# A change to a kernel

A Trainium2 kernel in raw Bass. Each change is traced through the code before it is run; then its result is given, and at the end why.

## The inputs

From the reference program:

~~~python
D_MODEL = 2048
BATCH = 1
SEQ = 256
DEPTH = 2
DEC_BATCH = 8
DEC_SEQ = 8
PAST_LEN = 2048
PAGE_SIZE = 128
N_EVEN = (DEPTH + 1) // 2
N_ODD = DEPTH // 2
NORM_EPS = 1e-5
NEG_INF = -1e30
SSD_INNER = D_MODEL
SSD_HEADDIM = 64
SSD_HEADS = SSD_INNER // SSD_HEADDIM
SSD_GROUPS = 4
SSD_STATE = 128
SSD_CONV = 4
SSD_CHUNK = 128
CONV_CH = SSD_INNER + 2 * SSD_GROUPS * SSD_STATE
SC_DIM = D_MODEL
SC_WIDTH = 3
EV_SPLITS = [SSD_INNER, CONV_CH, SSD_HEADS, SC_DIM, SC_DIM, SC_DIM, SC_DIM]
EV_IN = sum(EV_SPLITS)
EV_MIX = SSD_INNER + SC_DIM
ATT_HEADS = 16
KV_HEADS = 4
HEAD_DIM = 128
Q_PER_KV = ATT_HEADS // KV_HEADS
ATT_Q = ATT_HEADS * HEAD_DIM
ATT_KV = KV_HEADS * HEAD_DIM
ATT_IN = 2 * ATT_Q + 2 * ATT_KV
MOBA_BLOCK = 256
MOBA_TOPK = 3
MOBA_QCHUNK = 16
PAGES_PER_BLOCK = MOBA_BLOCK // PAGE_SIZE
N_MEM = 256
CA_HEADS = 4
CA_HEAD_DIM = 128
CA_W = CA_HEADS * CA_HEAD_DIM
kernel_name = 'hybrid_ssd_shortconv_moba_memxattn_step'
~~~

The reference program's inputs, by name, type and shape:

~~~text
x_prompt: float32 [1, 256, 2048]
x_sample: float32 [8, 8, 2048]
mem_prompt: float32 [1, 256, 2048]
cache_k: float32 [1, 160, 128, 4, 128]
cache_v: float32 [1, 160, 128, 4, 128]
page_table: int32 [8, 16]
state_conv: float32 [1, 8, 3, 3072]
state_ssm: float32 [1, 8, 32, 64, 128]
state_sc: float32 [1, 8, 2, 2048]
cache_mem_k: float32 [2, 8, 256, 4, 128]
cache_mem_v: float32 [2, 8, 256, 4, 128]
norm_mix_w: float32 [2, 2048]
norm_cross_w: float32 [2, 2048]
norm_mem_w: float32 [2, 2048]
final_norm_w: float32 [2048]
ev_w_in: float32 [1, 2048, 13344]
ev_conv_w: float32 [1, 4, 3072]
ev_conv_b: float32 [1, 3072]
ev_dt_bias: float32 [1, 32]
ev_a_log: float32 [1, 32]
ev_d_skip: float32 [1, 32]
ev_norm_w: float32 [1, 2048]
ev_sc_w: float32 [1, 3, 2048]
ev_w_out: float32 [1, 4096, 2048]
od_w_in: float32 [1, 2048, 5120]
od_w_out: float32 [1, 2048, 2048]
ca_w_q: float32 [2, 2048, 1024]
ca_w_kv: float32 [2, 2048, 1024]
ca_w_out: float32 [2, 512, 2048]
~~~

## The kernel

This version passes the check below. Parts that the changes do not touch are left out, as marked.

~~~python
from contextlib import ExitStack, contextmanager
import numpy as np
import concourse.bass as bass
from concourse import mybir
F32 = mybir.dt.float32
F32R = mybir.dt.float32r
I32 = mybir.dt.int32
ACT = mybir.ActivationFunctionType
ALU = mybir.AluOpType
AX = mybir.AxisListType
ds = bass.ds
D = 2048
KC = D // 128
TP = 256
NB, TS = 8, 8
TSA = NB * TS
T = TP + TSA
EPS = 1e-5
NEG = -1e30
SSD_HEADS, HD, GROUPS, NST = 32, 64, 4, 128
# ... lines 21 to 27 left out
NM, CAH = 256, 4
QSCALE = float(DH) ** -0.5
RAW, HI, AHEAD = 4, 3, 2
# ... lines 31 to 34 left out
VA_MIX, VA_CROSS, VA_FIN, VA_EV, VA_MEM, VA_N = 0, 32, 64, 80, 96, 128
VB_CW, VB_CB, VB_N = 0, 96, 120
VC_N = 48
def host_constants():
# ... lines 39 to 55 left out
    bi, hi, g, tok = row // 64, row // 32 % 2, row % 32 // TS, row % TS
# ... lines 57 to 71 left out
class Trunk:
    def __init__(self, nc, d):
        self.nc, self.d = nc, d
        self.src, self.through = [], []
        self.tile_bank, self.prior = [], []
        self.held = []
    def sems(self, label, names):
        made = {n: self.nc.alloc_semaphore(name=f"{label}_{n}") for n in names}
# ... lines 80 to 86 left out
    def at(self, name, kb, shape, dtype=F32):
        return self.nc.alloc_sbuf_tensor_at(name, shape, dtype, offset=BASE + int(kb * KB))
    def load(self, sp, n):
        if n >= RAW:
            sp.wait_ge(self.pe_tile, self.through[n - RAW])
        src, cols = self.src[n]
        sp.dma_start(self.w_raw[n % RAW][:].rearrange("p (k n) -> p k n", n=cols), src).then_inc(self.w_landed[n % RAW], 16)
    def high(self, act, n):
        act.wait_ge(self.w_landed[n % RAW], 16 * (n // RAW + 1))
        if n >= HI:
            act.wait_ge(self.pe_tile, self.through[n - HI])
        self.nc.scalar.activation(self.w_high[n % HI][:], self.w_raw[n % RAW][:], ACT.Copy).then_inc(self.w_hi, 1)
    def low(self, dve, n):
        dve.wait_ge(self.w_hi, n + 1)
        self.nc.vector.tensor_tensor(self.w_low[n % RAW][:], self.w_raw[n % RAW][:], self.w_high[n % HI][:].bitcast(F32),
                                     ALU.subtract).then_inc(self.w_lo, 1)
class Proj:
    def __init__(self, e, srcs, cols=128, ntok=T, banks=(0, 1, 2, 3)):
        self.e, self.ntok, self.slots = e, ntok, len(srcs)
        self.tps = cols // 128
        self.kch = KC // self.tps
        self.slot0, self.tile0 = len(e.src), len(e.tile_bank)
# ... lines 109 to 116 left out
    def bank(self, t):
        return self.e.bank[self.e.tile_bank[self.tile0 + t]]
    def parts(self, pe, t, rhs, ready=None):
        e, n, g = self.e, self.slot0 + t // self.tps, self.tile0 + t
        hi = e.w_high[n % HI][:].rearrange("p (k n) -> p k n", n=128 * self.tps)
        lo = e.w_low[n % RAW][:].rearrange("p (k n) -> p k n", n=128 * self.tps)
        cols = slice(128 * (t % self.tps), 128 * (t % self.tps) + 128)
        out = self.bank(t)[:, 0:self.ntok]
        if t % self.tps == 0:
            pe.wait_ge(e.w_hi, n + 1)
        if e.prior[g] is not None:
            pe.wait_ge(e.bank_free, e.prior[g] + 1)
# ... lines 129 to 134 left out
        if t % self.tps == 0:
            pe.wait_ge(e.w_lo, n + 1)
        for k in range(self.kch):
            m = e.nc.tensor.matmul(out, lo[:, k, cols], rhs(k)[0], start=False, stop=k == self.kch - 1)
            if k == self.kch - 1:
                m.then_inc(e.pe_tile, 1)
            yield
    def tile(self, pe, t, rhs, ready=None):
        for _ in self.parts(pe, t, rhs, ready):
            pass
# ... lines 145 to 148 left out
    def begin(self, pe, tiles, ks, rhs):
        e, n = self.e, self.slot0 + tiles[0] // self.tps
        pe.wait_ge(e.w_hi, n + 1)
        for t in tiles:
            if e.prior[self.tile0 + t] is not None:
                pe.wait_ge(e.bank_free, e.prior[self.tile0 + t] + 1)
            hi, out = self.halves(t)[0], self.bank(t)[:, 0:self.ntok]
# ... lines 156 to 158 left out
        pe.wait_ge(e.w_lo, n + 1)
        for t in tiles:
            lo, out = self.halves(t)[1], self.bank(t)[:, 0:self.ntok]
            for k in ks:
                e.nc.tensor.matmul(out, lo[:, k, :], rhs(k)[0], start=False, stop=False, skip_group_check=True)
    def end(self, pe, tiles, ks, rhs):
        e = self.e
        for t in tiles:
            (hi, lo), out = self.halves(t), self.bank(t)[:, 0:self.ntok]
            for k in ks:
                for w, x in ((hi, rhs(k)[0]), (hi, rhs(k)[1]), (lo, rhs(k)[0])):
                    m = e.nc.tensor.matmul(out, w[:, k, :], x, start=False, stop=k == ks[-1] and w is lo, skip_group_check=True)
# ... lines 171 to 176 stand in the diff
def wide_columns(w):
    wv = w.rearrange("(c p) n -> p c n", p=128)
    return [wv[:, :, 512 * j:512 * j + 512] for j in range(4)]
class Chain:
    def __init__(self, sem):
        self.sem, self.n = sem, 0
    def put(self, ins):
        ins.then_inc(self.sem, 1)
        self.n += 1
        return self.n
    def hold(self, eng, n=None):
        eng.wait_ge(self.sem, self.n if n is None else n)
class Fills:
    def __init__(self, e, s, banks):
        self.e, self.s, self.banks = e, s, banks
        self.items, self.nth, self.count = [], [], {"v": 0, "s": 0}
    def add(self, eng, parts, rows, width, out):
        self.items.append((eng, parts, rows, width, out))
        self.count[eng] += 1
        self.nth.append(self.count[eng])
        return len(self.items) - 1
    def out_of(self, eng, f):
        eng.wait_ge(self.s["out_" + self.items[f][0]], self.nth[f])
    def tensor(self, pe, f):
        nb = len(self.banks)
        _, parts, rows, _, _ = self.items[f]
        if f >= nb:
            self.out_of(pe, f - nb)
        for col, src, k, m in parts:
            t = self.e.nc.tensor.transpose(self.e.bank[self.banks[f % nb]][0:m, col:col + k], src, self.e.ident[0:k, 0:k])
        t.then_inc(self.s["turned"], 1)
    def copy(self, eng, f):
        who, _, rows, width, out = self.items[f]
        src = self.e.bank[self.banks[f % len(self.banks)]][0:rows, 0:width]
        if len(out.shape) == 3:
            src = src.rearrange("p (a b) -> p a b", a=out.shape[1])
        eng.wait_ge(self.s["turned"], f + 1)
        if who == "s":
            self.e.nc.scalar.activation(out, src, ACT.Copy).then_inc(self.s["out_s"], 1)
# ... lines 216 to 224 stand in the diff
        s = self.s = e.sems("open", self.SEMS)
# ... lines 226 to 238 stand in the diff
        self.crows = e.at("conv_rows", 188, [24, CONV_CH])
# ... lines 240 to 275 stand in the diff
        mem = d["mem_prompt"][0].rearrange("(t p) n -> p t n", p=128)
# ... lines 277 to 287 stand in the diff
               ("final_norm_w", 0, VA_FIN), ("ev_norm_w", 0, VA_EV),
               ("ev_conv_w", 1, VB_CW), ("ev_conv_b", 1, VB_CB), ("ev_sc_w", 2, 0)]
        for name, t, row in vec:
            a = d[name]
            if len(a.shape) > 1:
# ... lines 293 to 454 stand in the diff
        e, s = self.e, self.s
# ... lines 456 to 530 stand in the diff
    def __init__(self, e, p, opening):
        self.e, self.p, self.o = e, p, opening
        self.s = e.sems("conv", self.SEMS)
        self.pad = [e.at(f"conv_pad{i}", 182 + 1.375 * i, [128, self.PAD]) for i in range(2)]
        self.y = [e.at(f"conv_y{i}", 184.75 + 1.375 * i, [128, self.PAD]) for i in range(2)]
        self.chain = Chain(self.s["step"])
    def by_batch(self, a):
        return a[:, CW - 1 + TP:self.PAD].rearrange("p (b t) -> p b t", b=NB)
    def scalar(self, act, j):
        e, s, o, a = self.e, self.s, self.o, self.e.nc.scalar.activation
        if j < CCH:
# ... lines 542 to 547 left out
            a(self.by_batch(self.pad[j % 2])[:, :, 0:3], e.tail[:, j, 3:27].rearrange("p (b t) -> p b t", b=NB),
              ACT.Copy).then_inc(s["hist"], 1)
        if j:
# ... lines 551 to 556 left out
            a(e.tail[:, c, 3:27].rearrange("p (b t) -> p b t", b=NB), self.by_batch(self.pad[c % 2])[:, :, TS:TS + 3],
              ACT.Copy).then_inc(s["tails"], 1)
    def vector(self, dve, c):
# ... lines 560 to 569 left out
        v.tensor_tensor(self.by_batch(pad)[:, :, 3:11], p.bank(c)[:, TP:T].rearrange("p (b t) -> p b t", b=NB),
                        e.r[:, TP:T].rearrange("p (b t) -> p b t", b=NB), ALU.mult).then_inc(e.bank_free, 1)
        h.hold(dve)
        dve.wait_ge(e.bank_free, p.tile0 + c + 1)
        dve.wait_ge(s["hist"], c + 1)
# ... lines 575 to 586 left out
class ShortConv:
    PAD = SCW - 1 + TP + NB * (SCW - 1 + TS)
    SEMS = ["zeroed", "hist", "step", "conv_done", "tails", "gate", "made"]
    def __init__(self, e, p, opening):
        self.e, self.p, self.o = e, p, opening
        self.s = e.sems("sc", self.SEMS)
        self.t1 = e.at("sc_c", 182, [128, T])
        self.pad = e.at("sc_pad", 183.25, [128, self.PAD])
        self.y = e.at("sc_y", 184.625, [128, self.PAD])
        self.u = e.at("sc_u", 186, [128, T])
        self.t2 = e.at("sc_gate", 187.25, [128, T])
        self.chain = Chain(self.s["step"])
    def by_batch(self, a):
        return a[:, SCW - 1 + TP:self.PAD].rearrange("p (b t) -> p b t", b=NB)
    def hist(self, act, i):
        e = self.e
        e.nc.scalar.activation(self.by_batch(self.pad)[:, :, 0:2], e.sctail[:, i, 2:18].rearrange("p (b t) -> p b t", b=NB),
                               ACT.Copy).then_inc(self.s["hist"], 1)
# ... lines 605 to 632 left out
        bank, n = p.bank(t), self.PAD - SCW + 1
# ... lines 634 to 676 left out
class Scan:
# ... lines 678 to 680 left out
    SEMS = ["heads_in", "sel_in", "step", "exp_a", "minus_abs", "exped_u", "a_ready", "sums", "hi3", "lo3", "lo3_r", "dec_raw",
# ... lines 682 to 684 left out
    def __init__(self, e, opening, conv):
# ... lines 686 to 697 left out
        self.head = e.at("head_rows", 203.6875, [128, 2, SSD_HEADS])
# ... lines 699 to 709 left out
        self.xr, self.xd = e.at("scan_xr", 174, [128, 512]), e.at("scan_xd", 176, [128, 512])
# ... lines 711 to 742 left out
    def pool(self, pool):
        s, d = self.s, self.e.d
        pool.wait_ge(self.o.s["spilled"], 16)
        def load(q):
            pool.dma_start(self.s0[q % 4][:], group_rows(d["state_ssm"], self.ORDER[q % NB])[q // NB]).then_inc(self.s0_in[q % 4], 16)
# ... lines 748 to 876 left out
    def tensor(self, pe, kind, g, a):
# ... lines 878 to 943 left out
        if kind == "N":
# ... lines 945 to 958 left out
            for r in range(2):
                b = self.ORDER[2 * a + r]
                pe.wait_ge(s["s0t"], q + r + 1)
                for hh in range(8):
                    p0, c0 = 64 * (hh % 2), (hh // 2) * TSA + TS * b
# ... lines 964 to 1019 left out
    def vector(self, dve, kind, g, a):
        e, s, v, h = self.e, self.s, self.e.nc.vector, self.chain
        if kind == "A":
# ... lines 1023 to 1027 left out
            wide = lambda t: t[0:n, u, 8 * g:8 * g + 8].unsqueeze(2).to_broadcast([n, 8, HD])
# ... lines 1029 to 1035 left out
            v.tensor_tensor(by_head(self.xd), by_head(e.bank[self.XT]), wide(self.dtd), ALU.mult).then_inc(s["xr"], 1)
# ... lines 1037 to 1081 left out
    SEMS = ["silu", "gated", "first", "squared", "added", "sums", "var", "std", "rstd", "normed", "y_hi", "y_lo", "ysc_hi", "ysc_lo",
            "xt_in", "step"]
    def __init__(self, e, p, scan, sc):
        self.e, self.p, self.scan, self.sc = e, p, scan, sc
        self.s = e.sems("gate", self.SEMS)
        self.rg = e.at("group_r", 144, [128, GROUPS, T])
        self.z = [e.at(f"gate_z{i}", 149 + 1.25 * i, [128, T]) for i in range(2)]
        self.sq = e.at("gate_sq", 151.5, [128, T])
        self.acc = e.at("gate_sums", 152.75, [128, T])
        self.ysc_split = [e.at("ysc_hi", 184, [128, KC, T], F32R), e.at("ysc_lo", 154, [128, KC, T], F32R)]
        self.y_split = [e.at("y_hi", 84, [128, KC, T], F32R), e.at("y_lo", 124, [128, KC, T], F32R)]
# ... lines 1093 to 1151 left out
        e.nc.tensor.matmul(e.bank[6 + g % 2][:, 0:T], e.ones, self.acc[:], start=True, stop=True).then_inc(s["sums"], 1)
# ... lines 1153 to 1155 left out
        e.nc.vector.tensor_scalar(self.rg[:, g, :], e.bank[6 + g % 2][:, 0:T], 1.0 / 512, EPS, ALU.mult, ALU.add).then_inc(s["var"], 1)
# ... lines 1157 to 1182 left out
    SEMS = ["turned", "out_v", "out_s", "stored"]
    def __init__(self, e, scan, conv, sc):
        self.e, self.scan, self.conv, self.sc = e, scan, conv, sc
        self.s = e.sems("tails", self.SEMS)
        self.rows = [e.at(f"tail_rows{i}", 174 + 2 * i, [27, 512]) for i in range(4)]
        self.f = Fills(e, self.s, (3, 4, 5))
        self.count = CCH // 4 + KC // 4
        for i in range(self.count):
            src, c, n = (e.tail, 4 * i, 27) if i < 6 else (e.sctail, 4 * (i - 6), 18)
            self.f.add("s", [(128 * a, src[:, c + a, :], 128, n) for a in range(4)], n, 512, self.rows[i % 4][0:n, :])
    def tensor(self, pe, i):
        if i == 0:
            pe.wait_ge(self.scan.s["pst_out"], GROUPS)
            pe.wait_ge(self.scan.s["s0t"], NB * GROUPS)
            pe.wait_ge(self.conv.s["tails"], CCH)
            pe.wait_ge(self.sc.s["tails"], KC)
        if i < self.count:
            self.f.tensor(pe, i)
# ... lines 1201 to 1218 left out
    SEMS = ["squared", "added", "x_hi", "x_lo", "sums", "var", "std", "rstd"]
    def __init__(self, e, label, p, sq_kb, wcol=None, sums_bank=7):
        self.e, self.p, self.wcol, self.bank = e, p, wcol, sums_bank
        self.s = e.sems(label, self.SEMS)
        self.sq = [e.at(f"{label}_sq{i}", sq_kb + 1.25 * i, [128, T]) for i in range(2)]
        if wcol is not None:
            self.split = [e.at(f"{label}_x_hi", 104, [128, KC, T], F32R), e.at(f"{label}_x_lo", 184, [128, KC, T], F32R)]
# ... lines 1226 to 1255 left out
        e.nc.tensor.matmul(e.bank[self.bank][:, 0:T], e.ones, e.squares, start=True, stop=True).then_inc(s["sums"], 1)
# ... lines 1257 to 1259 left out
        e.nc.vector.tensor_scalar(e.r[:], e.bank[self.bank][:, 0:T], 1.0 / D, EPS, ALU.mult, ALU.add).then_inc(s["var"], 1)
# ... lines 1261 to 1436 left out
    def tensor(pe):
        for f, (parts, rows, _, _) in enumerate(fills):
            for name, value in arrivals.get(f, ()):
                pe.wait_ge(s[name], value)
            if f >= 8:
                pe.wait_ge(s[evac[f % 2]], (f - 8) // 2 + 1)
            for col, src, k, m in parts:
                t = nc.tensor.transpose(e.bank[f % 8][0:m, col:col + k], src, e.ident[0:k, 0:k])
            t.then_inc(s["turned"], 1)
# ... lines 1446 to 1463 left out
    SEMS = ["kr_in0", "kr_in1", "kr_in2", "vm_in", "v_in0", "v_in1", "v_in2", "turned", "turn_out", "zeroed", "q_out",
            "p_scores", "p_max", "p_exped", "p_recip", "p_probs", "scores", "negmax", "exped", "recips", "used", "o_rows", "o_turned",
            "tanh", "swish", "gated", "s_gated", "hi", "lo"]
    TN, PS, SS, OUT = (3, 4, 5), 2, 6, (7, 2)
    def __init__(self, e, layer, p_q, p_out, res_in, wcol):
        self.e, self.layer, self.p, self.po, self.rin = e, layer, p_q, p_out, res_in
# ... lines 1470 to 1482 left out
        self.split = [e.at(f"{L}_o_{p}", 140 + 5 * i, [128, CAH, T], F32R) for i, p in enumerate(("hi", "lo"))]
# ... lines 1484 to 1505 left out
        for b, at in enumerate((18, 18, 19, 19, 20, 20, 21, 22)):
# ... lines 1507 to 1516 left out
    def out_of(self, eng, key):
        eng.wait_ge(self.s["turn_out"], self.fill[key] + 1)
# ... lines 1519 to 1526 left out
        e, s, d, layer, m = self.e, self.s, self.e.d, self.layer, self.p.slot0
# ... lines 1528 to 1626 left out
        bank = e.bank[self.TN[self.fill[step] % 3]]
# ... lines 1628 to 1680 left out
        v.tensor_tensor(self.split[1][:, k, c], self.qt[:, k, c], self.split[0][:, k, c].bitcast(F32), ALU.subtract).then_inc(s["lo"], 1)
# ... lines 1682 to 1687 left out
        src = self.p.bank(t)[:, 0:T]
# ... lines 1689 to 1840 left out
class Moba:
    SEMS = ["tables_in", "table_in", "spilled", "xt_in", "rows_stored", "step", "tanh", "gated", "q_out",
            "turned", "turn_out", "scores", "own_scores", "biased", "own_biased", "biases", "exped", "recips", "v_used", "o_ready", "o_rows",
            "p_scores", "p_biased", "p_max", "p_exped", "p_recip", "p_probs", "g_hi", "g_lo", "gs_gated", "swish", "v_late0", "v_late1"]
# ... lines 1845 to 1891 left out
    def head(self, j):
        return [j - 11] if 11 <= j < 19 else [j - 15] if 23 <= j < 31 else []
    def heads_by(self, qr):
        return sum(len(self.head(j)) for j in range(len(self.order)) if 4 * j < qr)
# ... lines 1896 to 1929 left out
    def out_of(self, eng, key, f=0):
        eng.wait_ge(self.s["turn_out"], self.fill[key, f] + 1)
    def turned(self, eng, key, f=0):
# ... lines 1933 to 1942 left out
        src = e.d[f"cache_{kind}"][0].rearrange("n t h c -> n t (h c)")
# ... lines 1944 to 2006 left out
    def tensor(self, pe, step):
        e, s, nc, mm = self.e, self.s, self.e.nc, self.e.nc.tensor.matmul
        kind, U, a = step
        if kind == "rows":
# ... lines 2011 to 2013 left out
            src = self.kt[:, n, :] if n < 4 else self.vt[n % 2]
# ... lines 2015 to 2026 left out
        if kind == "S":
# ... lines 2028 to 2039 left out
            for j in range(4):
                bi, hi = divmod(j, 2)
# ... lines 2042 to 2056 left out
        if kind == "V":
# ... lines 2058 to 2060 left out
            if a < 4:
# ... lines 2062 to 2064 left out
                for g in range(4):
                    for j in range(4):
                        bi, hi = divmod(j, 2)
# ... lines 2068 to 2078 left out
            nc.tensor.transpose(self.turn_bank(pe, step)[:, 0:128], self.orows[:], e.ident).then_inc(s["turned"], 1)
# ... lines 2080 to 2097 left out
        if kind == "pO":
# ... lines 2099 to 2102 left out
            cs = slice(128 * (h // G4), 128 * (h // G4) + 128)
# ... lines 2104 to 2108 left out
        def bank(i=0):
            self.turned(act, step, i)
            return e.bank[self.TN[self.fill[step, i] % 3]]
# ... lines 2112 to 2214 left out
    def evacuate(self, dve, j):
# ... lines 2216 to 2218 left out
        src = p.bank(j)[:, 0:T]
# ... lines 2220 to 2279 left out
        bank, p = e.bank[self.SC], self.pp[n % self.CHUNKS][:]
# ... lines 2281 to 2311 left out
        bank = e.bank[self.PR]
# ... lines 2313 to 2463 left out
class Final:
    SEMS = ["normed", "turned", "evac_v", "evac_s", "stored"]
    def __init__(self, e, res):
        self.e, self.res = e, res
        self.s = e.sems("final", self.SEMS)
# ... lines 2469 to 2475 left out
    def tensor(self, pe):
        self.res.norm_tensor(pe)
        self.turn(pe)
    def vector(self, dve):
# ... lines 2480 to 2482 left out
        for c in range(KC):
            x = e.xt[:, c, :]
            e.nc.vector.scalar_tensor_tensor(x, x, e.va[:, VA_FIN + c:VA_FIN + c + 1], e.r[:], ALU.mult, ALU.mult).then_inc(self.s["normed"], 1)
# ... lines 2486 to 2489 left out
    def sync(self, sp):
        s, d, rows = self.s, self.e.d, self.rows
        for g in range(4):
            done = 3 * g + 3
            sp.wait_ge(s["evac_v"], (done + 1) // 2)
            sp.wait_ge(s["evac_s"], done // 2)
            cs = slice(512 * g, 512 * g + 512)
            sp.dma_start(d["y_prompt_o"][0].rearrange("(u p) n -> p u n", p=128)[:, :, cs], rows[:, 0:2, cs]).then_inc(s["stored"], 16)
            sp.dma_start(d["y_sample_o"].rearrange("b t n -> (b t) n")[:, cs], rows[0:TSA, 2, cs]).then_inc(s["stored"], 16)
        sp.wait_ge(s["stored"], 16 * 8)
def build(nc, d):
    e = Trunk(nc, d)
    with ExitStack() as ctx:
# ... lines 2503 to 2505 left out
        e.va, e.vb, e.vc = e.at("va", 2.375, [128, VA_N]), e.at("vb", 2.875, [128, VB_N]), e.at("vc", 3.375, [128, VC_N])
        e.xt = e.at("xt", 4, [128, KC, T])
# ... lines 2508 to 2511 left out
        e.w_low = [e.at(f"w_low{i}", 28 + 8 * i, [128, KC * 128], F32R) for i in range(RAW)]
        e.w_high = [e.at(f"w_high{i}", 60 + 8 * i, [128, KC * 128], F32R) for i in range(HI)]
# ... lines 2514 to 2516 left out
        e.xbc = lambda c: xs[:, c, :] if c < KC else bc[:, c - KC, :]
        e.ysc = e.at("ysc", 154, [128, KC, T])
        e.tail, e.sctail = e.at("conv_tail", 204, [128, CCH, 27]), e.at("sc_tail", 206.53125, [128, KC, 18])
        e.dt = e.at("dt", 200, [128, 3, SSD_HEADS])[:]
        e.spill = nc.dram_tensor("x_spill", [128, KC * T], F32).ap()
        e.bank = [ctx.enter_context(nc.psum_tensor(f"bank{i}", [128, 512], F32)) for i in range(8)]
        sem = lambda n: ctx.enter_context(nc.semaphore(n))
        e.pe_tile, e.bank_free, e.w_hi, e.w_lo = [sem(n) for n in ("pe_tile", "bank_free", "w_hi", "w_lo")]
# ... lines 2525 to 2531 stand in the diff
        p_evs = Proj(e, columns(d["ev_w_out"][0][D:2 * D, :], wide(0, 16)), banks=(0, 1))
        p_evy = Proj(e, columns(d["ev_w_out"][0][0:D, :], wide(0, 16)), banks=(0, 1))
        p_xq, p_xo = [None, None], [None, None]
        p_xq[0] = Proj(e, columns(d["ca_w_q"][0], wide(0, 8)), banks=(0, 1))
        p_xo[0] = Proj(e, wide_columns(d["ca_w_out"][0]), cols=512, banks=(0, 6, 5, 7))
        p_od = Proj(e, columns(d["od_w_in"][0], [128 * n for n in (16, 17, *range(8), 20, 21, 18, 19, *range(8, 16), 22, 23, *range(24, 40))]), banks=(0, 1))
        p_odo = Proj(e, columns(d["od_w_out"][0], wide(0, 16)), banks=(0, 1))
        p_xq[1] = Proj(e, columns(d["ca_w_q"][1], wide(0, 8)), banks=(0, 1))
        p_xo[1] = Proj(e, wide_columns(d["ca_w_out"][1]), cols=512, banks=(0, 6, 5, 7))
# ... lines 2541 to 2567 left out
~~~

## The check

Each version is built for the chip and then run in the instruction-level simulator with its race detector on. The run must end, and the outputs must be finite and agree with the reference within bounds. A version can fail by a data race, a semaphore race, a deadlock, NaN or inf, wrong values, a read of memory that it has not written, or a refusal by the build. The simulator fills memory that was never written with NaN and refuses most reads of bytes that still belong to an earlier tile. The race detector takes semaphore waits and drains, with what follows from them, as order. Queue order serves between TensorE's matmuls and transposes, except in the row-tile case below; on another engine it does not order a compute instruction's write after an earlier compute instruction's read, whatever the distance. It also counts as data races, when nothing orders them, two engines on one PSUM bank and 32-partition quadrant, reads included; two matmuls from different row tiles of one tiling mode into one bank and quadrant; and two Pool instructions in which different Q7 cores both read or both write the same 16 partitions, the cores being counted from each operand's start partition. A wait on an engine's compute instruction covers its earlier compute instructions. Most reads of SBUF or PSUM bytes last written under another tensor's name are refused, padding included.

## Change 1, to the kernel above

~~~diff
--- before.py
+++ after.py
@@ -171,6 +171,35 @@
             m.then_inc(e.pe_tile, 1)
     def done(self, eng, t):
         eng.wait_ge(self.e.pe_tile, self.tile0 + t + 1)
+class MemProj:
+    def __init__(self, e, w):
+        self.e = e
+        self.slot0 = self.tile0 = len(e.tile_bank)
+        wv = w.rearrange("(c p) n -> p c n", p=128)
+        for i in range(8):
+            half, g = divmod(i, 4)
+            e.src.append((wv[:, 4 * g:4 * g + 4, 512 * half:512 * half + 512], 512))
+            e.through.append(self.tile0 + i + 1)
+            e.prior.append(None)
+            e.tile_bank.append(2 * half + g % 2)
+    def slot(self, pe, i, split):
+        e, n, (half, g) = self.e, self.slot0 + i, divmod(i, 4)
+        hi, lo = [w[:].rearrange("p (k n) -> p k n", n=512) for w in (e.w_high[n % HI], e.w_low[n % RAW])]
+        pe.wait_ge(e.w_hi, n + 1)
+        for m in range(2):
+            out, cs = e.bank[2 * half + m][:], slice(128 * m, 128 * m + 128)
+            for k in range(4):
+                for part in range(2):
+                    e.nc.tensor.matmul(out, split[part][:, 4 * g + k, cs], hi[:, k, :], start=g == 0 and k == 0 and part == 0,
+                                       stop=False, skip_group_check=True)
+        pe.wait_ge(e.w_lo, n + 1)
+        for m in range(2):
+            out, cs = e.bank[2 * half + m][:], slice(128 * m, 128 * m + 128)
+            for k in range(4):
+                t = e.nc.tensor.matmul(out, split[0][:, 4 * g + k, cs], lo[:, k, :], start=False, stop=g == 3 and k == 3, skip_group_check=True)
+        t.then_inc(e.pe_tile, 1)
+    def done(self, eng, i):
+        eng.wait_ge(self.e.pe_tile, self.tile0 + i + 1)
 def columns(w, offs):
     wv = w.rearrange("(c p) n -> p c n", p=128)
     return [wv[:, :, o:o + 128] for o in offs]
@@ -216,9 +245,10 @@
         else:
             self.e.nc.vector.tensor_copy(out, src).then_inc(self.s["out_v"], 1)
 class Opening:
-    SEMS = ["consts_in", "memw_in", "rows_in", "mem_in0", "mem_in1", "mem_in2", "mem_in3", "x_in", "turned", "out_v", "out_s", "mem_hi", "mem_lo", "x_hi", "x_lo",
-            "mem_squares", "x_squares", "sums", "var", "std", "mem_r", "x_r", "dtw_in", "dtw", "dt_done", "dt_raw",
-            "dt_turned", "dt_out", "conv_in", "sc_in", "stored", "spilled"]
+    SEMS = ["consts_in", "memw_in", "rows_in", "mem_in0", "mem_in1", "mem_in2", "mem_in3", "x_in", "x_pad", "turned", "out_v", "out_s", "mem_hi_v", "mem_hi",
+            "mem_lo", "x_hi", "x_lo", "mem_squares", "x_squares", "mem_var", "mem_std", "sums", "var", "std", "mem_r", "x_r", "dtw_in", "dtw",
+            "dt_done", "dt_raw", "dt_turned", "dt_out", "conv_in", "sc_in", "stored", "spilled"]
+    X_AT = {4: 1, 5: 1, 6: 1, 7: 1, 8: 1, 9: 3, 10: 3, 11: 3, 12: 2}
     def __init__(self, e, kv):
         self.e, self.kv = e, kv
         nc = e.nc
@@ -226,13 +256,12 @@
         self.rows, self.wrows = e.at("vec_rows", 204, [128, 3, 128]), e.at("mem_w_rows", 205.5, [32, 128])
         self.mr = e.at("mem_rows", 84, [128, 2, D])
         self.xr = e.at("x_rows", 124, [128, 3, D])
-        self.junk = e.at("squares_out", 148, [128, D])
+        self.junk = e.at("squares_out", 16, [128, D])
         self.kvrows = e.at("kv_rows", 148, [128, 2, 2, 512])
-        self.kvt = [e.at("kv_turned0", 204, [128, 2, NM]), e.at("kv_turned1", 132, [128, 2, NM])]
         self.mem_split = [e.at("mem_hi", 156, [128, KC, NM], F32R), e.at("mem_lo", 172, [128, KC, NM], F32R)]
         self.memt = e.at("memt", 188, [128, KC, NM])
         self.ssq = e.at("row_squares", 27.75, [128, 5])
-        self.mem_rstd = e.at("mem_rstd", 26.5, [128, NM])
+        self.mem_rstd = e.at("mem_rstd", 26.5, [128, 2])
         self.wdt = [e.at(f"w_dt{i}", kb, [128, KC // 2, SSD_HEADS]) for i, kb in enumerate((24, 206))]
         self.wdts = e.at("w_dt_scaled", 126, [128, KC, SSD_HEADS])
         self.dtt = e.at("dt_rows", 130, [128, T])
@@ -240,36 +269,28 @@
         self.srows = e.at("sc_rows", 174, [16, D])
         f = self.f = Fills(e, s, (4, 5, 6))
         rows, mr, xr = self.rows, self.mr, self.xr
-        self.memw = f.add("v", [(0, self.wrows[:], 32, 128)], 128, 32, e.va[:, VA_MEM:VA_N])
+        self.memw = f.add("s", [(0, self.wrows[:], 32, 128)], 128, 32, e.va[:, VA_MEM:VA_N])
         self.mem = []
         for i in range(KC // 2):
             c = 2 * i
-            self.mem.append(f.add("vs"[i % 2], [(128 * (2 * a + m), mr[:, m, 128 * (c + a):128 * (c + a) + 128], 128, 128)
-                                                for a in range(2) for m in range(2)], 128, 512, self.memt[:, c:c + 2, :]))
+            self.mem.append(f.add("s", [(128 * (2 * a + m), mr[:, m, 128 * (c + a):128 * (c + a) + 128], 128, 128)
+                                        for a in range(2) for m in range(2)], 128, 512, self.memt[:, c:c + 2, :]))
         self.vec = [f.add("vsv"[i], [(0, rows[0:n, i, :], n, 128)], 128, n, dst)
                     for i, (n, dst) in enumerate(((VA_MEM, e.va[:, 0:VA_MEM]), (VB_N, e.vb[:]), (VC_N, e.vc[:])))]
-        self.x, self.kvf, self.hist = [], [[], []], []
-        for j in range(8):
-            for c in self.x_of(j):
-                cs = slice(128 * c, 128 * c + 128)
-                self.x.append(f.add("vs"[c % 2], [(0, xr[:, 0, cs], 128, 128), (128, xr[:, 1, cs], 128, 128),
-                                                  (256, xr[0:64, 2, cs], 64, 128)], 128, T, e.xt[:, c, :]))
-            if j:
-                self.head(0, j - 1)
-        for j in range(8):
-            self.head(*((1, j - 1) if j else (0, 7)))
-            if j in (4, 5):
-                c0 = 12 * (j - 4)
-                self.hist.append(f.add("vs"[j - 4], [(24 * (c - c0), self.crows[0:24, 128 * c:128 * c + 128], 24, 128)
-                                                     for c in range(c0, c0 + 12)], 128, 288, e.tail[:, c0:c0 + 12, 3:27]))
-        self.head(1, 7)
+        self.x = []
+        for c in range(KC):
+            cs = slice(128 * c, 128 * c + 128)
+            self.x.append(f.add("vs"[c % 2], [(128 * u, xr[:, u, cs], 128, 128) for u in range(3)], 128, T, e.xt[:, c, :]))
+        self.hist = []
+        for j in range(2):
+            c0 = 12 * j
+            self.hist.append(f.add("vs"[j], [(24 * (c - c0), self.crows[0:24, 128 * c:128 * c + 128], 24, 128)
+                                             for c in range(c0, c0 + 12)], 128, 288, e.tail[:, c0:c0 + 12, 3:27]))
         self.sc_hist = f.add("s", [(16 * c, self.srows[0:16, 128 * c:128 * c + 128], 16, 128) for c in range(KC)], 128, 256,
                              e.sctail[:, :, 2:18])
-    def x_of(self, j):
-        return [c for p in ((0,), (1,), (2, 3), (4,), (5,), (6,), (7,), ())[j] for c in (2 * p, 2 * p + 1)]
-    def head(self, layer, j):
-        self.kvf[layer].append(self.f.add("s", [(128 * m, self.kvt[layer][:, j % 2, 128 * m:128 * m + 128], 128, 128) for m in range(2)],
-                                          128, 256, self.kvrows[:, j // 4, :, 128 * (j % 4):128 * (j % 4) + 128]))
+    def x_of(self, i):
+        c0 = sum(n for j, n in self.X_AT.items() if j < i)
+        return range(c0, c0 + self.X_AT.get(i, 0))
     def sync(self, sp):
         e, s, d = self.e, self.s, self.e.d
         sp.dma_start(e.const[:], d["c_main"]).then_inc(s["consts_in"], 16)
@@ -277,11 +298,9 @@
         for i in range(4):
             cs = slice(512 * i, 512 * i + 512)
             sp.dma_start(self.mr[:, :, cs], mem[:, :, cs]).then_inc(s[f"mem_in{i}"], 16)
-        e.load(sp, 0)
+            e.load(sp, i)
         sp.dma_start(self.xr[:, 0:2, :], d["x_prompt"][0].rearrange("(t p) n -> p t n", p=128)).then_inc(s["x_in"], 16)
         sp.dma_start(self.xr[0:64, 2, :], d["x_sample"].rearrange("b t n -> (b t) n")).then_inc(s["x_in"], 16)
-        for n in range(1, RAW):
-            e.load(sp, n)
     def pool(self, pool):
         e, s, d, f = self.e, self.s, self.e.d, self.f
         vec = [("norm_mix_w", 0, VA_MIX), ("norm_cross_w", 0, VA_CROSS),
@@ -293,162 +312,169 @@
                 a = a.rearrange("a b -> (a b)" if len(a.shape) == 2 else "a b c -> (a b c)")
             n = a.shape[0] // 128
             pool.dma_start(self.rows[row:row + n, t, :], a.rearrange("(r p) -> r p", p=128)).then_inc(s["rows_in"], 16)
+        e.nc.gpsimd.memset(self.xr[TSA:128, 2, :], 0.0).then_inc(s["x_pad"], 1)
         w = d["ev_w_in"][0].rearrange("(c p) n -> p c n", p=128)[:, :, OFF_DT:OFF_DT + SSD_HEADS]
         pool.wait_ge(s["x_in"], 32)
         for i in range(2):
             pool.dma_start(self.wdt[i][:], w[:, KC // 2 * i:KC // 2 * i + KC // 2, :]).then_inc(s["dtw_in"], 16)
-        for layer in range(2):
-            for kv, name in enumerate(("mem_k_o", "mem_v_o")):
-                f.out_of(pool, self.kvf[layer][4 * kv + 3])
-                pool.dma_start(d[name][layer, 0].rearrange("(t p) h n -> p t (h n)", p=128), self.kvrows[:, kv]).then_inc(s["stored"], 16)
-            if layer == 0:
-                pool.wait_ge(s["x_lo"], KC)
-                pool.dma_start(e.spill, e.xt[:].rearrange("p c t -> p (c t)")).then_inc(s["spilled"], 16)
-                pool.wait_ge(s["mem_lo"], 2 * KC)
-                pool.dma_start(self.crows[0:24, :], d["state_conv"][0].rearrange("b j n -> (b j) n")).then_inc(s["conv_in"], 16)
-                pool.wait_ge(e.pe_tile, self.kv[1].tile0 + 8)
-                pool.dma_start(self.srows[0:16, :], d["state_sc"][0].rearrange("b j n -> (b j) n")).then_inc(s["sc_in"], 16)
-    def mem_rhs(self, k):
-        return self.mem_split[0][:, k, :], self.mem_split[1][:, k, :]
-    def row_sums(self, pe, u0, units):
+        def store(layer, half):
+            pool.wait_ge(e.bank_free, self.kv[layer].tile0 + 4 * half + 4)
+            pool.dma_start(d[("mem_k_o", "mem_v_o")[half]][layer, 0].rearrange("(t p) h n -> p t (h n)", p=128), self.kvrows[:, half]).then_inc(s["stored"], 16)
+        store(0, 0)
+        store(0, 1)
+        pool.wait_ge(s["mem_lo"], 2 * KC)
+        pool.dma_start(self.crows[0:24, :], d["state_conv"][0].rearrange("b j n -> (b j) n")).then_inc(s["conv_in"], 16)
+        pool.wait_ge(s["x_lo"], KC)
+        pool.dma_start(e.spill, e.xt[:].rearrange("p c t -> p (c t)")).then_inc(s["spilled"], 16)
+        store(1, 0)
+        pool.wait_ge(e.pe_tile, self.kv[1].tile0 + 8)
+        pool.dma_start(self.srows[0:16, :], d["state_sc"][0].rearrange("b j n -> (b j) n")).then_inc(s["sc_in"], 16)
+        store(1, 1)
+    def row_sums(self, pe):
         nc, e = self.e.nc, self.e
-        for i, n in enumerate(units):
-            m = nc.tensor.matmul(e.bank[7][:, 128 * i:128 * i + n], self.ssq[0:n, u0 + i:u0 + i + 1].to_broadcast([n, 128]),
+        for i, n in enumerate((128, 128, TSA)):
+            m = nc.tensor.matmul(e.bank[7][:, 128 * i:128 * i + n], self.ssq[0:n, 2 + i:3 + i].to_broadcast([n, 128]),
                                  e.ident[0:n, 0:n], start=True, stop=True)
         m.then_inc(self.s["sums"], 1)
+    def turn_mem(self, pe, q):
+        s, f = self.s, self.f
+        pe.wait_ge(s[f"mem_in{q}"], 16)
+        for i in (2 * q, 2 * q + 1):
+            if i in (3, 4):
+                pe.wait_ge(s["mem_hi_v"], 2 * (i - 3) + 2)
+            if i > 4:
+                pe.wait_ge(s["mem_hi"], 2 * (i - 5) + 2)
+            f.tensor(pe, self.mem[i])
     def tensor(self, pe):
         e, s, f, nc = self.e, self.s, self.f, self.e.nc
         pe.wait_ge(s["consts_in"], 16)
         pe.wait_ge(s["memw_in"], 16)
         f.tensor(pe, self.memw)
-        for n, i in enumerate(self.mem):
-            if n % 2 == 0:
-                pe.wait_ge(s[f"mem_in{n // 2}"], 16)
-            f.tensor(pe, i)
-        for j in range(8):
-            self.kv[0].tile(pe, j, self.mem_rhs, (lambda pe, k: pe.wait_ge(s["mem_lo"], k + 1)) if j == 0 else None)
-            if j == 0:
-                pe.wait_ge(s["mem_squares"], 2)
-                self.row_sums(pe, 0, (128, 128))
+        self.turn_mem(pe, 0)
+        self.turn_mem(pe, 1)
+        for i in range(16):
+            layer, j = divmod(i, 8)
+            if layer == 0 and j < 4:
+                pe.wait_ge(s["mem_lo"], 4 * j + 4)
+            if layer == 1 and j < 4:
+                pe.wait_ge(s["mem_lo"], KC + 4 * j + 4)
+            if layer and j % 4 == 0:
+                pe.wait_ge(e.bank_free, self.kv[0].tile0 + j + 4)
+            self.kv[layer].slot(pe, j, self.mem_split)
+            if i < 2:
+                self.turn_mem(pe, i + 2)
+            if i == 1:
                 pe.wait_ge(s["rows_in"], 16 * 7)
-                for i in self.vec:
-                    f.tensor(pe, i)
+                for k, v in enumerate(self.vec):
+                    pe.wait_ge(s["mem_hi"], 2 * k + 8)
+                    f.tensor(pe, v)
+            if i == 4:
                 pe.wait_ge(s["x_in"], 32)
-            if j == 4:
+                pe.wait_ge(s["x_pad"], 1)
+            if i == 8:
                 pe.wait_ge(s["x_squares"], 3)
+                self.row_sums(pe)
+            for c in self.x_of(i):
+                f.tensor(pe, self.x[c])
+            if i == 13:
+                pe.wait_ge(s["dtw"], 2)
                 pe.wait_ge(s["var"], 1)
-                self.row_sums(pe, 2, (128, 128, TSA))
-            for c in self.x_of(j):
-                f.tensor(pe, self.x[c])
-            if j:
-                pe.wait_ge(e.bank_free, self.kv[0].tile0 + j)
-                f.tensor(pe, self.kvf[0][j - 1])
-        pe.wait_ge(s["dtw"], 2)
-        pe.wait_ge(s["var"], 2)
-        for k in range(KC):
-            f.out_of(pe, self.x[k])
-            c = 32 * (k % 4)
-            m = nc.tensor.matmul(e.bank[7][c:c + 32, 0:T], self.wdts[:, k, :], e.xt[:, k, :], start=k < 4, stop=k >= KC - 4, skip_group_check=True)
-        m.then_inc(s["dt_done"], 1)
-        for j in range(8):
-            self.kv[1].tile(pe, j, self.mem_rhs, (lambda pe, k: pe.wait_ge(s["mem_lo"], KC + k + 1)) if j == 0 else None)
-            pe.wait_ge(e.bank_free, self.kv[0].tile0 + 8 + j)
-            f.tensor(pe, self.kvf[1][j - 1] if j else self.kvf[0][7])
-            if j == 2:
+                for k in range(KC):
+                    f.out_of(pe, self.x[k])
+                    c = 32 * (k % 4)
+                    m = nc.tensor.matmul(e.bank[7][c:c + 32, 0:T], self.wdts[:, k, :], e.xt[:, k, :], start=k < 4, stop=k >= KC - 4, skip_group_check=True)
+                m.then_inc(s["dt_done"], 1)
+                pe.wait_ge(s["conv_in"], 16)
+                f.tensor(pe, self.hist[0])
+            if i == 14:
                 pe.wait_ge(s["dt_raw"], 1)
                 for u, n in ((0, 128), (1, 128), (2, TSA)):
                     for c in range(4):
                         m = nc.tensor.matmul(e.bank[7][0:n, 32 * u:32 * u + 32], self.dtt[:, 128 * u:128 * u + n], e.ident[:, 32 * c:32 * c + 32],
                                              start=c == 0, stop=c == 3)
                 m.then_inc(s["dt_turned"], 1)
-            if j in (4, 5):
-                if j == 4:
-                    pe.wait_ge(s["conv_in"], 16)
-                f.tensor(pe, self.hist[j - 4])
+                f.tensor(pe, self.hist[1])
     def tensor_late(self, pe, j):
         f, s = self.f, self.s
-        if j == 0:
-            pe.wait_ge(self.e.bank_free, self.kv[1].tile0 + 8)
-            f.tensor(pe, self.kvf[1][7])
         if j == 4:
             pe.wait_ge(s["sc_in"], 16)
             f.tensor(pe, self.sc_hist)
     def mem_high(self, act, layer, c):
         e = self.e
-        e.nc.scalar.activation(self.mem_split[0][:, c, :], self.memt[:, c, :], ACT.Copy,
+        src = self.memt[:, c, :] if layer else e.bank[self.f.banks[self.mem[c // 2] % 3]][:, 256 * (c % 2):256 * (c % 2) + 256]
+        e.nc.scalar.activation(self.mem_split[0][:, c, :], src, ACT.Copy,
                                scale=e.va[:, VA_MEM + KC * layer + c:VA_MEM + KC * layer + c + 1]).then_inc(self.s["mem_hi"], 1)
+    def mem_scalar(self, act, i):
+        act.wait_ge(self.s["turned"], self.mem[i] + 1)
+        self.mem_high(act, 0, 2 * i)
+        self.mem_high(act, 0, 2 * i + 1)
+        self.f.copy(act, self.mem[i])
     def scalar(self, act):
         e, s, f, nc = self.e, self.s, self.f, self.e.nc
         act.dma_start(self.wrows[:], e.d["norm_mem_w"].rearrange("a (r p) -> (a r) p", p=128)).then_inc(s["memw_in"], 16)
+        f.copy(act, self.memw)
+        f.copy(act, self.mem[0])
+        f.copy(act, self.mem[1])
+        e.high(act, 0)
         f.out_of(act, self.memw)
-        for i in range(KC // 2):
-            if i % 2:
-                f.copy(act, self.mem[i])
-            f.out_of(act, self.mem[i])
-            self.mem_high(act, 0, 2 * i)
-            self.mem_high(act, 0, 2 * i + 1)
+        self.mem_scalar(act, 2)
+        self.mem_scalar(act, 3)
+        e.high(act, 1)
+        for i in range(16):
+            if i < 2:
+                self.mem_scalar(act, 2 * i + 4)
+                self.mem_scalar(act, 2 * i + 5)
+            e.high(act, i + AHEAD)
+            if i == 2:
+                f.copy(act, self.vec[1])
+                for m in range(2):
+                    if m:
+                        act.wait_ge(s["mem_squares"], 1)
+                    nc.scalar.activation(self.junk[:], self.mr[:, m, :], ACT.Square, accum_out=self.ssq[:, m:m + 1]).then_inc(s["mem_squares"], 1)
+            if i == 3:
+                act.wait_ge(s["mem_var"], 1)
+                nc.scalar.activation(self.mem_rstd[:], self.mem_rstd[:], ACT.Sqrt).then_inc(s["mem_std"], 1)
             if i == 4:
-                e.high(act, 0)
-        for m in range(2):
-            if m:
-                act.wait_ge(s["mem_squares"], 1)
-            nc.scalar.activation(self.junk[:], self.mr[:, m, :], ACT.Square, accum_out=self.ssq[:, m:m + 1]).then_inc(s["mem_squares"], 1)
-        e.high(act, 1)
-        f.copy(act, self.vec[1])
-        act.wait_ge(s["var"], 1)
-        nc.scalar.activation(self.mem_rstd[:], self.mem_rstd[:], ACT.Sqrt).then_inc(s["std"], 1)
-        act.wait_ge(s["x_in"], 32)
-        for j in range(8):
-            e.high(act, j + AHEAD)
-            if j == 0:
+                act.wait_ge(s["mem_squares"], 2)
+                act.wait_ge(s["x_in"], 32)
                 f.out_of(act, self.vec[0])
-            for c in self.x_of(j - 1) if j else ():
+            if 5 <= i < 9:
+                self.kv[0].done(act, i - 1)
+                for c in range(4 * (i - 5), 4 * (i - 5) + 4):
+                    self.mem_high(act, 1, c)
+            if 5 <= i < 8:
+                u = i - 5
+                n = 128 if u < 2 else TSA
+                if u:
+                    act.wait_ge(s["x_squares"], u)
+                nc.scalar.activation(self.junk[0:n, :], self.xr[0:n, u, :], ACT.Square, accum_out=self.ssq[0:n, 2 + u:3 + u]).then_inc(s["x_squares"], 1)
+            if i == 10:
+                act.wait_ge(s["var"], 1)
+                nc.scalar.activation(e.r[:], e.r[:], ACT.Sqrt).then_inc(s["std"], 1)
+            if i == 9:
+                act.wait_ge(s["x_squares"], 3)
+            for c in self.x_of(i):
                 if c % 2:
                     f.copy(act, self.x[c])
                 f.out_of(act, self.x[c])
                 self.x_high(act, c)
-            if j < 3:
-                n = 128 if j < 2 else TSA
-                if j:
-                    act.wait_ge(s["x_squares"], j)
-                else:
-                    act.wait_ge(s["mem_squares"], 2)
-                nc.scalar.activation(self.junk[0:n, :], self.xr[0:n, j, :], ACT.Square, accum_out=self.ssq[0:n, 2 + j:3 + j]).then_inc(s["x_squares"], 1)
-            if j == 2:
-                act.wait_ge(s["x_squares"], 3)
-            if j >= 2:
-                f.copy(act, self.kvf[0][j - 2])
-            if j == 5:
-                act.wait_ge(s["var"], 2)
-                nc.scalar.activation(e.r[:], e.r[:], ACT.Sqrt).then_inc(s["std"], 1)
-        self.kv[0].done(act, 7)
-        for c in range(KC):
-            self.mem_high(act, 1, c)
-        f.copy(act, self.kvf[0][6])
-        for j in range(8):
-            e.high(act, 8 + j + AHEAD)
-            if j == 0:
-                continue
-            if j == 2:
-                act.wait_ge(s["stored"], 32)
-            f.copy(act, self.kvf[1][j - 2] if j >= 2 else self.kvf[0][7])
-            if j == 6:
+            if i == 15:
                 f.copy(act, self.hist[1])
     def x_high(self, act, c):
         e = self.e
         e.nc.scalar.activation(e.a_split[0][:, c, :], e.xt[:, c, :], ACT.Copy,
                                scale=e.va[:, VA_MIX + c:VA_MIX + c + 1]).then_inc(self.s["x_hi"], 1)
     def scalar_late(self, act, j):
-        f, s = self.f, self.s
-        if j == 0:
-            f.copy(act, self.kvf[1][6])
-        if j == 1:
-            f.copy(act, self.kvf[1][7])
         if j == 5:
-            f.copy(act, self.sc_hist)
+            self.f.copy(act, self.sc_hist)
     def mem_low(self, dve, layer, c):
-        e, s = self.e, self.s
-        dve.wait_ge(s["mem_hi"], KC * layer + c + 1)
+        e, s, i = self.e, self.s, c // 2
+        if layer == 0 and i < 2:
+            dve.wait_ge(s["mem_hi_v"], c + 1)
+        else:
+            dve.wait_ge(s["mem_hi"], KC * layer + c - 3)
+        if layer == 0 and c % 2 == 0:
+            self.f.out_of(dve, self.mem[i])
         e.nc.vector.scalar_tensor_tensor(self.mem_split[1][:, c, :], self.memt[:, c, :], e.va[:, VA_MEM + KC * layer + c:VA_MEM + KC * layer + c + 1],
                                          self.mem_split[0][:, c, :].bitcast(F32), ALU.mult, ALU.subtract).then_inc(s["mem_lo"], 1)
     def x_low(self, dve, c):
@@ -456,75 +482,81 @@
         dve.wait_ge(s["x_hi"], c + 1)
         e.nc.vector.scalar_tensor_tensor(e.a_split[1][:, c, :], e.xt[:, c, :], e.va[:, VA_MIX + c:VA_MIX + c + 1],
                                          e.a_split[0][:, c, :].bitcast(F32), ALU.mult, ALU.subtract).then_inc(s["x_lo"], 1)
-    def kv_out(self, dve, layer, j):
-        e, s, f, p = self.e, self.s, self.f, self.kv[layer]
-        p.done(dve, j)
-        prior = self.kvf[layer][j - 2] if j >= 2 else self.kvf[0][6 + j] if layer else None
-        if prior is not None:
-            dve.wait_ge(s["turned"], prior + 1)
-        e.nc.vector.tensor_tensor(self.kvt[layer][:, j % 2, :], p.bank(j)[:, 0:NM], self.mem_rstd[:], ALU.mult).then_inc(e.bank_free, 1)
+    def rows_out(self, dve, layer, half):
+        e, s = self.e, self.s
+        self.kv[layer].done(dve, 4 * half + 3)
+        if layer:
+            dve.wait_ge(s["stored"], 32)
+        for m in range(2):
+            for c in range(2):
+                cs = slice(256 * c, 256 * c + 256)
+                e.nc.vector.tensor_scalar(self.kvrows[:, half, m, cs], e.bank[2 * half + m][:, cs], self.mem_rstd[:, m:m + 1], None,
+                                          ALU.mult).then_inc(e.bank_free, 1)
     def vector(self, dve):
         e, s, f, v = self.e, self.s, self.f, self.e.nc.vector
-        f.copy(dve, self.memw)
         f.out_of(dve, self.memw)
-        for i in range(KC // 2):
-            if i % 2 == 0:
-                f.copy(dve, self.mem[i])
-            if i:
-                self.mem_low(dve, 0, 2 * i - 2)
-                self.mem_low(dve, 0, 2 * i - 1)
-        self.mem_low(dve, 0, 14)
-        self.mem_low(dve, 0, 15)
+        for i in range(2):
+            dve.wait_ge(s["turned"], self.mem[i] + 1)
+            for c in (2 * i, 2 * i + 1):
+                src = e.bank[f.banks[self.mem[i] % 3]][:, 256 * (c % 2):256 * (c % 2) + 256]
+                v.tensor_scalar(self.mem_split[0][:, c, :], src, e.va[:, VA_MEM + c:VA_MEM + c + 1], None, ALU.mult).then_inc(s["mem_hi_v"], 1)
+            for c in (2 * i, 2 * i + 1):
+                self.mem_low(dve, 0, c)
         e.low(dve, 0)
-        dve.wait_ge(s["sums"], 1)
-        v.tensor_scalar(self.mem_rstd[:], e.bank[7][:, 0:NM], 1.0 / D, EPS, ALU.mult, ALU.add).then_inc(s["var"], 1)
-        f.copy(dve, self.vec[0])
-        f.copy(dve, self.vec[2])
+        for c in range(4, 8):
+            self.mem_low(dve, 0, c)
         e.low(dve, 1)
-        f.out_of(dve, self.vec[0])
-        dve.wait_ge(s["std"], 1)
-        v.reciprocal(self.mem_rstd[:], self.mem_rstd[:]).then_inc(s["mem_r"], 1)
-        dve.wait_ge(s["mem_r"], 1)
-        for j in range(8):
-            if j:
-                self.kv_out(dve, 0, j - 1)
-                for c in self.x_of(j - 1)[::2]:
+        for i in range(16):
+            if i < 2:
+                for c in range(4 * i + 8, 4 * i + 12):
+                    self.mem_low(dve, 0, c)
+            if i == 2:
+                f.copy(dve, self.vec[0])
+                f.copy(dve, self.vec[2])
+            e.low(dve, i + AHEAD)
+            if i == 2:
+                dve.wait_ge(s["mem_squares"], 2)
+                v.tensor_scalar(self.mem_rstd[:], self.ssq[:, 0:2], 1.0 / D, EPS, ALU.mult, ALU.add).then_inc(s["mem_var"], 1)
+            if i == 4:
+                f.out_of(dve, self.vec[0])
+                dve.wait_ge(s["mem_std"], 1)
+                v.reciprocal(self.mem_rstd[:], self.mem_rstd[:]).then_inc(s["mem_r"], 1)
+                dve.wait_ge(s["mem_r"], 1)
+            if i in (5, 9, 13):
+                self.rows_out(dve, *{5: (0, 0), 9: (0, 1), 13: (1, 0)}[i])
+            if 5 <= i < 9:
+                for c in range(4 * (i - 5), 4 * (i - 5) + 4):
+                    self.mem_low(dve, 1, c)
+            if i == 9:
+                dve.wait_ge(s["sums"], 1)
+                v.tensor_scalar(e.r[:], e.bank[7][:, 0:T], 1.0 / D, EPS, ALU.mult, ALU.add).then_inc(s["var"], 1)
+                dve.wait_ge(s["x_squares"], 3)
+            for c in self.x_of(i):
+                if c % 2 == 0:
                     f.copy(dve, self.x[c])
-            e.low(dve, j + AHEAD)
-            for c in self.x_of(j - 1) if j else ():
+            for c in self.x_of(i):
                 self.x_low(dve, c)
-            if j == 5:
-                dve.wait_ge(s["sums"], 2)
-                v.tensor_scalar(e.r[:], e.bank[7][:, 0:T], 1.0 / D, EPS, ALU.mult, ALU.add).then_inc(s["var"], 1)
-            if j == 6:
-                dve.wait_ge(s["std"], 2)
+            if i == 11:
+                dve.wait_ge(s["std"], 1)
                 v.reciprocal(e.r[:], e.r[:]).then_inc(s["x_r"], 1)
-        for i in range(2):
-            k = slice(KC // 2 * i, KC // 2 * i + KC // 2)
-            if i == 0:
+            if i == 12:
                 dve.wait_ge(s["dtw_in"], 32)
-            n = e.va[:, VA_MIX + KC // 2 * i:VA_MIX + KC // 2 * i + KC // 2].unsqueeze(2).to_broadcast([128, KC // 2, SSD_HEADS])
-            v.tensor_tensor(self.wdts[:, k, :], self.wdt[i][:], n, ALU.mult).then_inc(s["dtw"], 1)
-        self.kv_out(dve, 0, 7)
-        for c in range(KC):
-            self.mem_low(dve, 1, c)
-        for j in range(8):
-            if j:
-                self.kv_out(dve, 1, j - 1)
-            e.low(dve, 8 + j + AHEAD)
-            if j == 0:
+                for k0 in range(2):
+                    k = slice(KC // 2 * k0, KC // 2 * k0 + KC // 2)
+                    n = e.va[:, VA_MIX + KC // 2 * k0:VA_MIX + KC // 2 * k0 + KC // 2].unsqueeze(2).to_broadcast([128, KC // 2, SSD_HEADS])
+                    v.tensor_tensor(self.wdts[:, k, :], self.wdt[k0][:], n, ALU.mult).then_inc(s["dtw"], 1)
+            if i == 14:
                 dve.wait_ge(s["dt_done"], 1)
                 dve.wait_ge(s["x_r"], 1)
                 v.tensor_tensor(self.dtt[:], e.bank[7][:, 0:T], e.r[:], ALU.mult).then_inc(s["dt_raw"], 1)
-            if j == 4:
+                f.copy(dve, self.hist[0])
+            if i == 15:
                 dve.wait_ge(s["dt_turned"], 1)
                 v.tensor_copy(e.dt[:, 0:2, :], e.bank[7][:, 0:64].rearrange("p (u h) -> p u h", u=2)).then_inc(s["dt_out"], 1)
                 v.tensor_copy(e.dt[0:TSA, 2, :], e.bank[7][0:TSA, 64:96]).then_inc(s["dt_out"], 1)
-            if j == 5:
-                f.copy(dve, self.hist[0])
     def vector_late(self, dve, j):
         if j == 0:
-            self.kv_out(dve, 1, 7)
+            self.rows_out(dve, 1, 1)
 class Conv:
     PAD = CW - 1 + TP + NB * (CW - 1 + TS)
     SEMS = ["zeroed", "hist", "step", "conv_done", "silu_done", "tails"]
@@ -2525,7 +2557,7 @@
         e.w_landed = [sem(f"w_landed{j}") for j in range(RAW)]
         w_ev = d["ev_w_in"][0]
         wide = lambda off, n: [off + 128 * j for j in range(n)]
-        kv = [Proj(e, columns(d["ca_w_kv"][l], wide(0, 8)), ntok=NM) for l in range(2)]
+        kv = [MemProj(e, d["ca_w_kv"][l]) for l in range(2)]
         p_xbc = Proj(e, columns(w_ev, wide(OFF_XBC, CCH)), banks=(0, 1))
         p_sc = Proj(e, columns(w_ev, [OFF_SC + D * q + 128 * i for i in range(KC) for q in (1, 2, 0, 3)]), banks=(0, 1))
         p_z = Proj(e, columns(w_ev, wide(OFF_Z, 16)), banks=(0, 1))
~~~

### Trace

1. Hunks in order.
   - `MemProj` replaces `Proj` for the two memory projections. It has 8 slots of [128, 4, 512] weights, accumulates in banks 0 to 3, and gives one `pe_tile` increment per slot.
   - `SEMS` gains `x_pad`, `mem_hi_v`, `mem_var` and `mem_std`. `X_AT` schedules 16 x fills.
   - `junk` moves to 16 KB, `kvt` goes, and `mem_rstd` becomes [128, 2].
   - All memory fills become "s". The kv fills go, and the x fills use three 128-row blocks.
   - `sync` loads weights 0 to 3 between the memory loads. `pool` adds a memset of the x pad and reorders stores and loads.
   - `tensor`, `scalar` and `vector` are rewritten as loops over 16 slots. DVE makes the high part of the first two memory fills from PSUM, ACT the others.
   - `rows_out` replaces `kv_out`, with four `bank_free` increments per call.
   - `build` makes `MemProj` objects.

2. Does slot bookkeeping still agree? `e.through.append(self.tile0 + i + 1)` gives 1..16, and `slot` adds one to `pe_tile` each time. `tile_bank` is 0,1,0,1,2,3,2,3 per layer. A later Proj in bank 0 should find tile 10 as prior and wait for `bank_free` 11, bank 1 for 12. `rows_out(1, 0)` ends at 12, with bank 0 finished at 10. The constructor lines of `Proj` are left out, but the numbers fit. `high` and `low` run n = 0, 1, then 2..17, as before.

3. Do fill numbers follow issue order? memw 0, mem 1..8, vec 9..11, x 12..27, hist 28 and 29, sc_hist 30. PE issues memw, mem 0..3, then mem 4,5 after slot 0 and mem 6,7 and vec after slot 1. `X_AT` sums to 1+1+1+1+1+3+3+3+2 = 16, ending at slot 12; hist follows at 13 and 14. On ACT the copies run memw, mem 0..7, vec[1], odd x, hist[1]; on DVE vec[0], vec[2], even x, hist[0]. Both match `nth`.

4. Are the fill banks reused safely by PE? `Fills` has banks (4, 5, 6). mem[3] is fill 4 and overwrites fill 1 in bank 5: `out_of` gives the ACT copy, and `pe.wait_ge(s["mem_hi_v"], 2)` the DVE reads. mem[4] waits 4. mem[5] waits `mem_hi` 2, which is mem[2] finished. vec[0] (fill 9) overwrites mem[5], whose second high is number 8, and the wait is 8; vec[2] waits 12 for mem[7]. The overwrites are ordered.

5. Can the readers of one fill bank meet? For mem[0], fill 1 is in `banks[1]`, bank 5. ACT runs `f.copy(act, self.memw)`, then `f.copy(act, self.mem[0])`. That copy waits `turned` ≥ 2 and reads bank 5, columns 0:512, all 128 partitions, raising `out_s` to 2.
   DVE runs `f.out_of(dve, self.memw)`, which is `out_s` ≥ 1, then `dve.wait_ge(s["turned"], self.mem[i] + 1)`, also 2. It then issues `v.tensor_scalar(self.mem_split[0][:, c, :], src, ...)` with `src = e.bank[f.banks[self.mem[i] % 3]][...]`, again bank 5, all partitions, columns 0:256 and 256:512.

6. Does anything order those two reads? DVE's only wait for the mem[0] copy is `self.f.out_of(dve, self.mem[i])` inside `mem_low`, issued after both `tensor_scalar` reads. ACT waits for nothing from DVE before its copy; `mem_hi_v` is waited for by PE and by DVE itself. The memw copy being complete (`out_s` 1) says nothing about the next ACT instruction. So ACT and DVE are both released by the same `turned` value and read bank 5 on the same four quadrants unordered. The Trainium skill's PSUM page states that a ScalarE read with a VectorE read on one bank and quadrant raises `PSUM_COLLISION`, so harmless read-read sharing does not apply.

7. The next trip repeats it: mem[1] is fill 2, bank 6, with ACT `f.copy(act, self.mem[1])` against two DVE reads gated by `turned` ≥ 3. By then DVE has waited `out_s` ≥ 2 for mem[0], not 3 for mem[1]. Nothing closes it. For mem[2] on, `mem_scalar` puts high reads and copy on ACT alone, and DVE reads `memt` after `out_of`, so later fills are clean.

8. Could a deadlock stop the run earlier? PE turns mem 0..2 at once, and mem[3] needs only the DVE highs and the ACT copy, neither of which needs PE further. Slot 0 needs `mem_lo` 4, `w_hi` 1 and `w_lo` 1; `high(0)` comes after two copies, and DVE gives lows 0..3 before `e.low(dve, 0)`. Middle trip: ACT at i = 5 needs `pe_tile` 5 for `high(7)` and done(4), which PE reaches without it. Slot 8 needs `bank_free` 4 (DVE i = 5), `mem_lo` 20 and `x_squares` 3 (ACT i = 7). Slot 12 needs `bank_free` 8 from DVE i = 9, after slot 7. x[10] at PE i = 10 needs x[7], copied by ACT at i = 9 once `pe_tile` is 9. Slot 15 needs `w_hi` 16 from ACT i = 13. No cycle.

9. New storage: `junk` covers 16..24 KB, the top of `xt` (4..24), from within chunk 9 on. ACT writes it last at i = 7; chunks 9 and up are filled at i = 10 onward, after `x_squares` ≥ 3 on both engines at i = 9. The x pad is rows 64..127 of block 2: Pool memsets it, PE waits `x_pad`, and its columns 320..383 are not copied. `mem_hi` is rewritten for layer 1 at i = 5 after done(4), the last reader of chunks 0..3; i = 8 waits slot 7 for chunks 12..15. `crows` over `memt` waits `mem_lo` 32. `srows` over `mem_lo` waits `pe_tile` 16.

10. Operands: each `matmul` writes 512 fp32 columns, one bank, with `start` only on the first matmul of each bank. Two bank groups use different banks. `tensor_scalar` takes a single PSUM input and writes SBUF. No rule is broken there.

11. Weighing: bookkeeping, values and progress hold. The finding is the pair of unordered reads of bank 5, then bank 6, by ACT and DVE at the very start. It is missing order on every schedule, since no semaphore path joins them. The forecast is a data race on a PSUM bank.

Verdict before the run: it fails with a data race (chance of passing: 4 in 100).

### Result

The version failed with a data race.

~~~text
PsumBankConflict: PSUM bank conflict (core 0): Activation READ(bank5) and the earlier DVE READ(bank5) both use PSUM bank 5, partitions 0-31, and nothing orders them: the earlier instruction is DVE instruction #2 and engine Activation is only synchronized with DVE instructions through #0.
Prior Instruction I-10892 : DVE TensorScalarPtr out=[dt.float32r@mem_hi_82_set+256:[[4096, 128], [1, 256]]] in=[dt.float32@bank5_set+256:[[512, 128], [1, 256]], dt.float32@va_50_set+97:[[128, 128], [1, 1]]] op0=AluOpType.mult reverse0=False op1=AluOpType.bypass reverse1=False apply_transpose=False is_tensor_scalar_addr=False is_scalar_tensor_tensor=False is_tensor_tensor_scan=False negate_second_output=False  update:S[open_mem_hi_v]++1
Current Instruction I-9426 : ACT Activation wait:S[open_turned]>=2 out=[dt.float32@memt_84_set:[[4096, 128], [1, 512]]] in=[dt.float32@bank5_set:[[512, 128], [1, 512]], 0, 1, 0] func=ActivationFunctionType.Copy  update:S[open_out_s]++1
~~~

## Trying a fix

Steps 5 to 7 found this: the current `open_turned` ≥ 2 copy is ACT's `mem[0]`; prior I-10892 is DVE's second bank 5 high read. `mem[1]` repeats it in bank 6. Before those copies, ACT must wait for `mem_hi_v` 2 and 4, leaving DVE's early highs first.

~~~diff
--- before.py
+++ after.py
@@ -414,5 +414,7 @@
         act.dma_start(self.wrows[:], e.d["norm_mem_w"].rearrange("a (r p) -> (a r) p", p=128)).then_inc(s["memw_in"], 16)
         f.copy(act, self.memw)
+        act.wait_ge(s["mem_hi_v"], 2)
         f.copy(act, self.mem[0])
+        act.wait_ge(s["mem_hi_v"], 4)
         f.copy(act, self.mem[1])
         e.high(act, 0)
~~~

Each ACT copy now follows both DVE reads of its bank. The new risk is a cycle, but the `mem[0]` highs need only the ACT memw copy and PE's turn; the `mem[1]` highs follow two lows that need only the already released `mem[0]` copy. Later fills keep their bank readers on one engine or ordered. No storage or count changes. A hidden fault in left-out users of `Opening` remains possible, so confidence is high but not complete. Chance of passing: 85 in 100.

The patched version passed the check.

The pass confirms that ACT's waits for `mem_hi_v` 2 and 4 close the race and make no cycle; the patched version was not run on a chip. The patch cures the fault and gives up the overlap of each of the two ACT copies with DVE's reads of that bank. The wait for 4, in bank 6, was not tested alone. The forecast says the two lows "need only the already released `mem[0]` copy"; each also waits for `mem_hi_v`, raised by the `mem[0]` highs.

## Why change 1 failed

The deciding rule is that two engines may not be unordered on one PSUM bank and quadrant, reads included. It is in the check's text, and the Trainium skill's PSUM page agrees: it measured such reads as colliding, mostly with wrong data, so a chip is exposed wherever the reads overlap; this version was not run there. In the kernel before the change each memory fill had one PSUM reader, its copy; `mem_high` read `memt` after `out_of`.

The trace in hindsight. The forecast before the run was right. Steps 5 and 6 decided it, and their findings hold. Step 8 has three slips. PE does not turn `mem[2]` at once: it is fill 3, in the bank of fill 0, so PE first waits for the ACT copy of `memw`, and for `mem_in1` as well. PE waits for `x_squares` 3 after slot 8 and before `row_sums`, so slot 8 itself does not need it. Three ACT copies, the one of `memw` included, precede `e.high(act, 0)`, not two. None of them makes a cycle. Step 10's 512 columns and single `start` per bank hold for the matmuls of `slot` alone; those of `row_sums` and of the dt product, in bank 7, write fewer columns and several of them have `start`. Step 7's bank 6 pair follows from the code, but no message reports it; in the patched version the wait for `mem_hi_v` 4 orders it. The failed run does not settle steps 8 to 10. The pass of the patched version supports their findings on progress, storage and operands, under the simulator only. Step 2 rested partly on the left-out `Proj` constructor lines and said so.

To carry over. When a change makes a second engine access a PSUM bank directly, check that a wait or a drain, or what follows from them, orders it against the other engine's accesses to that bank and quadrant, reads included. A shared wait on the producer's semaphore does not order the two readers.
